# A change to a kernel

A Trainium2 kernel in Tile. Each change is traced through the code before it is run; then its result is given, and at the end why.

## The inputs

From the reference program:

~~~python
D_MODEL = 1024
BATCH = 1
SEQ = 1024
DEPTH = 1
GRID_W = 64
CTX_LEN = 256
F_GROUPS = 4
F_GROUP_DIM = 128
F_WIDTH = F_GROUPS * F_GROUP_DIM
DN_HEADS = 8
DN_HEAD_DIM = 128
DN_WIDTH = DN_HEADS * DN_HEAD_DIM
CONV_K = 3
CHUNK = 64
N_DIR = 2
IN_SPLITS = (F_WIDTH, F_WIDTH, 3 * DN_WIDTH, DN_WIDTH, N_DIR * DN_HEADS, N_DIR * DN_HEADS, D_MODEL, D_MODEL)
IN_COLS = sum(IN_SPLITS)
IN_OFFSETS = tuple(int(o) for o in np.cumsum(IN_SPLITS)[:-1])
DEEPNORM_ALPHA = (2 * DEPTH) ** 0.25
DEEPNORM_BETA = (8 * DEPTH) ** -0.25
EPS = 1e-6
kernel_name = 'hybrid_fourier_deltanet_dit'
_drawn_inputs = setup_inputs
def setup_inputs(seed: int = 0) -> dict:
    key = jax.random.key(seed)
    ks = jax.random.split(key, 17)
    f32 = jnp.float32
    def nrm(k, shape, scale):
        return jax.random.normal(k, shape, f32) * scale
    x = nrm(ks[0], (BATCH, SEQ, D_MODEL), 1.0)
    c = nrm(ks[1], (BATCH, D_MODEL), 1.0)
    ctx = nrm(ks[2], (BATCH, CTX_LEN, D_MODEL), 1.0)
    c_ctx = nrm(ks[3], (D_MODEL,), 1.0)
    w_mod = nrm(ks[4], (DEPTH, D_MODEL, 3 * D_MODEL), 0.5 * D_MODEL ** -0.5)
    b_mod = nrm(ks[5], (DEPTH, 3 * D_MODEL), 0.02)
    w_in = nrm(ks[6], (DEPTH, D_MODEL, IN_COLS), D_MODEL ** -0.5)
    conv_w = nrm(ks[7], (DEPTH, CONV_K, 3 * DN_WIDTH), CONV_K ** -0.5)
    a_log = jnp.log(jax.random.uniform(ks[8], (DEPTH, N_DIR, DN_HEADS), f32, 1.0, 16.0))
    dt = jnp.exp(jax.random.uniform(ks[9], (DEPTH, N_DIR, DN_HEADS), f32, math.log(1e-3), math.log(1e-1)))
    dt_bias = dt + jnp.log(-jnp.expm1(-dt))
    dn_norm_w = 1.0 + nrm(ks[10], (DEPTH, DN_HEAD_DIM), 0.02)
    w_dn_out = nrm(ks[11], (DEPTH, DN_WIDTH, D_MODEL), DEEPNORM_BETA * DN_WIDTH ** -0.5)
    w_fmix = nrm(ks[12], (DEPTH, F_GROUPS, F_GROUP_DIM, F_GROUP_DIM), F_GROUP_DIM ** -0.5)
    w_f_out = nrm(ks[13], (DEPTH, F_WIDTH, D_MODEL), DEEPNORM_BETA * F_WIDTH ** -0.5)
    w_out = nrm(ks[14], (DEPTH, D_MODEL, D_MODEL), DEEPNORM_BETA * D_MODEL ** -0.5)
    ln_g = 1.0 + nrm(ks[15], (DEPTH, D_MODEL), 0.02)
    ln_b = nrm(ks[16], (DEPTH, D_MODEL), 0.02)
    return {'x': x, 'c': c, 'ctx': ctx, 'c_ctx': c_ctx, 'w_mod': w_mod, 'b_mod': b_mod,
            'w_in': w_in, 'conv_w': conv_w, 'a_log': a_log, 'dt_bias': dt_bias,
            'dn_norm_w': dn_norm_w, 'w_dn_out': w_dn_out, 'w_fmix': w_fmix, 'w_f_out': w_f_out,
            'w_out': w_out, 'ln_g': ln_g, 'ln_b': ln_b}
def setup_inputs(seed=0):
    import zlib
    import numpy as np
    out = dict(_drawn_inputs(seed))
    spreads = {}
    factors = {'ctx': 8.0,
     'c_ctx': 8.0,
     'b_mod': 8.0,
     'a_log': 8.0,
     'dt_bias': 6.395,
     'dn_norm_w': 180.849,
     'ln_g': 22.608,
     'ln_b': 23.165,
     'w_fmix': 4.782,
     'w_f_out': 4.876}
    for name, (base, spread) in spreads.items():
        noise = np.random.default_rng([zlib.crc32(name.encode()), seed]).standard_normal(out[name].shape)
        drawn = base * np.exp(spread * noise) if base else spread * noise
        out[name] = jnp.asarray(drawn.astype(out[name].dtype))
    for name, factor in factors.items():
        out[name] = (out[name] * factor).astype(out[name].dtype)
    return out
~~~

## The kernel

This version passes the check below. Parts that the changes do not touch are left out, as marked.

~~~python
import itertools
from contextlib import ExitStack
import numpy as np
import concourse.bass as bass
import concourse.tile as tile
from concourse import mybir
F32 = mybir.dt.float32
F32R = mybir.dt.float32r
BF16 = mybir.dt.bfloat16
I32 = mybir.dt.int32
AF = mybir.ActivationFunctionType
ALU = mybir.AluOpType
PSUM = bass.MemoryType.PSUM
DRAM = bass.MemoryType.DRAM
P = 128
D = 1024
NT = 1024
NX = 256
KT = D // P
HEADS = 8
NCH = NT // P
NXC = NX // P
NU = NCH + NXC
GROUPS = (range(0, 4), range(4, 8), range(8, NU))
RATE = 1.5
GA, GB, EY, GATE1 = 0.3, 0.0021, 0.6, True
TAKE = (2, 2, 2, 2, 2, 1, 1, 4)
EPS = 1e-6
ALPHA = 2.0 ** 0.25
NEG = -1e30
QSCALE = 128.0 ** -0.5
BLK_FVAL, BLK_FGATE, BLK_Q, BLK_K, BLK_V, BLK_DG, BLK_RF, BLK_RD, BLK_BD = 0, 4, 8, 16, 24, 32, 40, 48, 56
class Net:
    def __init__(self, tc, es, a, out, dbg=None):
        self.tc, self.es, self.a, self.out = tc, es, a, out
        self.nc = tc.nc
        self.dbg = dbg or {}
    def pool(self, name, bufs=1, es=None, **kw):
        return (es or self.es).enter_context(self.tc.tile_pool(name=name, bufs=bufs, **kw))
    def dump(self, name, ap, idx=None):
        if name in self.dbg:
            dst = self.dbg[name]
            if idx is not None:
                dst = dst[idx]
            if ap.dtype == F32R:
                ap = ap.bitcast(F32)
            self.nc.sync.dma_start(out=dst, in_=ap)
    def rsqrt(self, pool, x, shape, tag):
        v = self.nc.vector
        y = pool.tile(shape, F32, tag=tag + "y", name=tag + "y")
        t = pool.tile(shape, F32, tag=tag + "t", name=tag + "t")
# ... lines 52 to 59 left out
        return y
    def split(self, x, hi, lo, eng=None):
        self.nc.scalar.copy(out=hi, in_=x)
        (eng or self.nc.gpsimd).tensor_tensor(out=lo, in0=x, in1=hi.bitcast(F32), op=ALU.subtract)
    def turns(self):
        self.turn = not self.turn
        return self.nc.vector if self.turn else self.nc.gpsimd
    def mm3(self, ps, lh, ll, rh, rl, first, last):
        mm = self.nc.tensor.matmul
        mm(ps, lhsT=lh, rhs=rh, start=first, stop=False)
        mm(ps, lhsT=lh, rhs=rl, start=False, stop=False)
        mm(ps, lhsT=ll, rhs=rh, start=False, stop=last)
    def constants(self):
        nc, a = self.nc, self.a
        c = self.cpool
        def parts(tile, spec):
            at, r = 0, []
            for n, pat, kw in spec:
                ap = tile[:, at:at + n]
                at += n
                r.append(ap.rearrange(pat, **kw) if pat else ap)
            return r
        di = ("p (d i) -> p d i", dict(d=2))
        self.cst = c.tile([P, a["cst"].shape[1]], F32, name="cst")
# ... lines 84 to 86 left out
        self.cst0 = self.start.tile([P, a["cst0"].shape[1]], F32, name="cst0")
# ... lines 88 to 91 left out
        self.ident_b = c.tile([P, P], BF16, name="ident_b")
        nc.vector.tensor_copy(out=self.ident_b, in_=self.ident)
        self.mask = c.tile([P, 2, P], BF16, name="mask")
        nc.vector.tensor_copy(out=self.mask, in_=mask)
        self.sel = c.tile([64, 16], F32R, name="sel")
        for r in (0, 32):
            nc.vector.tensor_copy(out=self.sel[r:r + 32], in_=self.ident[r:r + 32, r:r + 16])
    def psums(self):
        self.ps_main = self.pool("ps_main", 2, space=PSUM)
        self.ps_s = self.pool("ps_s", 4, space=PSUM)
    def main(self):
        return self.ps_main.tile([P, NT], F32, tag="main", name="main")
    def s(self):
        return self.ps_s.tile([P, 512], F32, tag="s", name="s")
    def weight(self, src, k=KT):
        raw = self.wp.tile([P, KT, P], F32, tag="wraw", name="wraw")
        hi = self.wp.tile([P, KT, P], F32R, tag="whi", name="whi")
        lo = self.wp.tile([P, KT, P], F32R, tag="wlo", name="wlo")
        self.nc.sync.dma_start(out=raw[:, :k], in_=src)
        self.split(raw[:, :k], hi[:, :k], lo[:, :k], self.turns() if self.both else None)
        return hi, lo
    def latent(self, src, rhs, k, done):
        def job(w):
            hi, lo = w
            rh, rl = rhs
            ps = self.main()
            for kt in range(k):
                for half in range(2):
                    s = slice(512 * half, 512 * half + 512)
                    self.mm3(ps[:, s], hi[:, kt], lo[:, kt], rh[:, kt, s], rl[:, kt, s], kt == 0, kt == k - 1)
                yield 1.3
            done(ps)
        return src, k, job
    def win(self, blk, done):
        return self.latent(self.a["win"][blk], (self.hh, self.hl), KT, done)
    def winx(self, blk, done):
        def job(w):
            hi, lo = w
            ps = self.s()[:, :NX]
            for kt in range(KT):
                self.mm3(ps, hi[:, kt], lo[:, kt], self.xh[:, kt], self.xl[:, kt], kt == 0, kt == KT - 1)
            yield 2.6
            done(ps)
        return self.a["win"][blk], KT, job
    def plain(self, f):
        def job(w):
            f()
            yield 0.0
        return None, 0, job
# ... lines 141 to 143 left out
        def fetch(i):
            for j in range(i, len(jobs)):
                if jobs[j][0] is not None:
                    if j not in ahead:
                        ahead[j] = self.weight(jobs[j][0], jobs[j][1])
                    return
# ... lines 150 to 155 left out
    def weave(self, lead, fill, rate):
        owed = 0.0
        for t in lead:
            owed += t * rate
            while owed > 0:
                q = next(fill, None)
                if q is None:
                    owed = float("-inf")
                    break
                owed -= q
    def pe_add(self, x, n, erow, ec):
        nc = self.nc
        ps = self.s()
        for r in range(2):
            nc.tensor.matmul(ps[64 * r:64 * r + 64], lhsT=self.ident[0:16, 2 * n + r:2 * n + r + 1].to_broadcast([16, 64]),
                             rhs=erow, start=True, stop=True)
        nc.vector.tensor_tensor(out=x[:, 0:512], in0=ps, in1=x[:, 0:512], op=ALU.add)
        nc.gpsimd.tensor_tensor(out=x[:, 512:], in0=x[:, 512:], in1=ec, op=ALU.add)
    def codes(self, pool):
        er = pool.tile([16, 512], F32, name="er")
        ec = pool.tile([P, 512], F32, name="ec")
        self.nc.scalar.dma_start(out=er, in_=self.a["er"])
        self.nc.scalar.dma_start(out=ec, in_=self.a["ec"])
        return er, ec
    def head(self, first):
        nc, a = self.nc, self.a
        v, act, gp = nc.vector, nc.scalar, nc.gpsimd
        hp = self.hpool
        self.hh = hp.tile([P, KT, NT], F32R, tag="hh", name="hh")
        self.hl = hp.tile([P, KT, NT], F32R, tag="hl", name="hl")
        self.xh = self.start.tile([P, KT, NX], F32R, name="xh")
        self.xl = self.start.tile([P, KT, NX], F32R, name="xl")
        with ExitStack() as es:
            sp = self.pool("ln", 1, es)
            t = sp.tile([P, KT, 2], F32, name="silt")
            cs = sp.tile([P, KT, 2], F32, name="cs")
# ... lines 192 to 195 left out
            xT = sp.tile([P, KT, NT + NX], F32, name="xT")
            def tiles(k, src):
                x = sp.tile([P, D], F32, tag="x", name=f"x{k}", bufs=8)
                nc.sync.dma_start(out=x, in_=src)
                return x
            def normalise(xs):
                m = len(xs)
                st = sp.tile([P, m, 2, 6], F32, tag=f"st{m}", name="st", bufs=2)
                mv = sp.tile([P, m, 2], F32, tag=f"mv{m}", name="mv", bufs=2)
# ... lines 205 to 208 left out
                ve = sp.tile([P, m], F32, tag=f"ve{m}", name="ve", bufs=2)
                v.tensor_scalar(out=ve, in0=mv[:, :, 1], scalar1=EPS, scalar2=None, op0=ALU.add)
                rs = self.rsqrt(sp, ve, [P, m], f"lnr{m}")
                nb = sp.tile([P, m], F32, tag=f"nb{m}", name="nb", bufs=2)
# ... lines 213 to 219 left out
            def transposed(xs, off):
                m = len(xs) * P
                for kt in range(KT):
                    ps = self.s()[:, :m]
                    for i, x in enumerate(xs):
                        nc.tensor.transpose(out=ps[:, i * P:(i + 1) * P], in_=x[:, kt * P:(kt + 1) * P],
                                            identity=self.ident)
                    act.copy(out=xT[:, kt, off:off + m], in_=ps)
# ... lines 228 to 230 left out
            for g in range(4):
                if g == 1:
                    ws = [self.weight(a["win"][b]) for b in first]
                for k2 in range(KT):
                    w = sp.tile([P, 512], F32, tag="wmod", name="wmod", bufs=5)
                    nc.sync.dma_start(out=w, in_=a["wm"][g][:, k2])
                    wm.append(w)
            mod = sp.tile([P, 4, 2, 2, 2], F32, name="mod")
            def modulation(g):
# ... lines 240 to 242 left out
                row = sp.tile([2, 512], F32, tag="mrow", name="mrow")
# ... lines 244 to 252 left out
            def modulate(g):
                m = mod[:, g]
                for kt in (2 * g, 2 * g + 1):
                    for s, cols, hi, lo in ((0, slice(0, NT), self.hh, self.hl), (1, slice(NT, NT + NX), self.xh, self.xl)):
                        x = xT[:, kt, cols]
                        v.tensor_scalar(out=x, in0=x, scalar1=m[:, kt % 2, 1, s:s + 1], scalar2=m[:, kt % 2, 0, s:s + 1],
                                        op0=ALU.mult, op1=ALU.add)
                        self.split(x, hi[:, kt], lo[:, kt], self.turns())
            def begin(g):
                for kt in (2 * g, 2 * g + 1):
                    for ps, (wh, wl) in zip(out, ws):
                        for half in range(2):
                            c = slice(512 * half, 512 * half + 512)
                            self.mm3(ps[:, c], wh[:, kt], wl[:, kt], self.hh[:, kt, c], self.hl[:, kt, c],
                                     kt == 0, kt == KT - 1)
# ... lines 268 to 292 left out
    def tables(self, bd, sp):
        nc = self.nc
        v, act, gp = nc.vector, nc.scalar, nc.gpsimd
        NC = NCH + NXC
# ... lines 297 to 304 left out
        t = lambda nm: sp.tile(sh, F32, name=nm)
        keep = lambda nm: g.tile(sh, F32, name=nm)
# ... lines 307 to 324 left out
        ea = sp.tile([P, 16], F32, name="ea")
# ... lines 326 to 329 left out
        G, Gl = t("G"), t("Gl")
# ... lines 331 to 342 left out
        self.grow = g.tile([64, NC * P], F32R, name="grow")
        nc.vector.memset(self.grow.bitcast(F32), 0.0)
        for c0 in range(0, NC, 4):
# ... lines 346 to 354 left out
    def conv(self, pool, ps, blk, dst, n, view=lambda x: x, bufs=4):
        v, act = self.nc.vector, self.nc.scalar
        w = lambda i: self.cw[:, blk:blk + 1, i]
        x = pool.tile([P, n], F32, tag="tmp", name="cv", bufs=bufs)
        act.mul(out=x, in_=ps, mul=w(1))
        v.scalar_tensor_tensor(out=x[:, 1:], in0=ps[:, :n - 1], scalar=w(0), in1=x[:, 1:], op0=ALU.mult, op1=ALU.add)
        v.scalar_tensor_tensor(out=x[:, :n - 1], in0=ps[:, 1:], scalar=w(2), in1=x[:, :n - 1], op0=ALU.mult, op1=ALU.add)
        t = pool.tile([P, n], F32, tag="tmp", name="th", bufs=bufs)
        act.activation(out=t, in_=x, func=AF.Tanh, scale=0.5)
        v.scalar_tensor_tensor(out=dst, in0=view(t), scalar=1.0, in1=view(x), op0=ALU.add, op1=ALU.mult)
    def silu2(self, pool, ps, tag, bufs):
        v, act = self.nc.vector, self.nc.scalar
        t = pool.tile([P, NT], F32, tag=tag, name="silu2", bufs=bufs)
        act.activation(out=t, in_=ps, func=AF.Tanh, scale=0.5)
        v.scalar_tensor_tensor(out=t, in0=t, scalar=1.0, in1=ps, op0=ALU.add, op1=ALU.mult)
        return t
    def context_jobs(self, pool):
        jobs = []
        for h in range(HEADS):
            for i, blk in enumerate((BLK_K, BLK_V)):
                def done(ps, h=h, i=i, blk=blk):
                    o = pool.tile([P, NX], F32, tag="cx", name="cx", bufs=2)
                    self.conv(pool, ps, blk + h - BLK_Q, o, NX, bufs=3)
                    self.nc.scalar.dma_start(out=self.kvx[h][:, i], in_=o)
                jobs.append(self.winx(blk + h, done))
        return jobs
    def tok(self, src, units):
        ps = self.s()
        for i, u in enumerate(units):
            self.nc.tensor.transpose(out=ps[:, i * P:(i + 1) * P], in_=src(u), identity=self.ident)
        return ps
    def norms(self, ps, units, ss):
        for i, u in enumerate(units):
            junk = self.dn.tile([P, P], F32, tag="junk", name="junk")
            self.nc.scalar.activation(out=junk, in_=ps[:, i * P:(i + 1) * P], func=AF.Square, accum_out=ss[:, u:u + 1])
    def qkv_jobs(self, h, G):
        nc, dn = self.nc, self.dn
        v, act, gp = nc.vector, nc.scalar, nc.gpsimd
        ch = lambda x: x.rearrange("p (c i) -> p c i", i=P)
        def begin():
            G.kq = dn.tile([P, NCH, 2, P], F32, tag="kq", name="kq", bufs=2)
            G.x = dn.tile([P, 2, NX], F32, tag="kvx", name="kvx", bufs=2)
            nc.scalar.dma_start(out=G.x, in_=self.kvx[h])
            G.k = lambda u: G.kq[:, u, 0] if u < NCH else G.x[:, 0, (u - NCH) * P:(u - NCH + 1) * P]
            G.q = lambda u: G.kq[:, u, 1]
            G.ss = dn.tile([P, 2, NU], F32, tag="ss", name="ss", bufs=2)
            G.vt = dn.tile([P, NU, P], F32, tag="vt", name="vt", bufs=2)
            G.small = lambda nm, shape: dn.tile(shape, F32, tag=nm, name=nm, bufs=2)
        def k_done(ps):
            begin()
            self.conv(dn, ps, 8 + h, G.kq[:, :, 0], NT, ch)
            G.ktok = dn.tile([P, NU, P], F32, tag="ktok", name="ktok")
            for us in GROUPS:
                pk = self.tok(G.k, us)
                self.norms(pk, us, G.ss[:, 0])
                n = len(us)
                v.tensor_copy(out=G.ktok[:, us[0]:us[0] + n], in_=pk[:, :n * P].rearrange("p (u e) -> p u e", u=n))
        def q_done(ps):
# ... lines 413 to 428 left out
        def v_done(ps):
            vT = dn.tile([P, NT], F32, tag="tmp", name="vT", bufs=4)
            self.conv(dn, ps, 16 + h, vT, NT)
            src = lambda u: vT[:, u * P:(u + 1) * P] if u < NCH else G.x[:, 1, (u - NCH) * P:(u - NCH + 1) * P]
            for us in GROUPS:
                pv = self.tok(src, us)
                for i, u in enumerate(us):
                    act.mul(out=G.vt[:, u], in_=pv[:, i * P:(i + 1) * P], mul=G.sv[:, u:u + 1])
        return [self.win(BLK_K + h, k_done), self.win(BLK_Q + h, q_done), self.win(BLK_V + h, v_done)]
    def deltanet(self, h, G, side):
        nc, dn = self.nc, self.dn
        v, act, gp = nc.vector, nc.scalar, nc.gpsimd
        col = lambda t, d, u: t[:, 8 * d + h, u:u + 1]
        zp = G.zp = dn.tile([P, 2, NU + NCH, P], F32, tag="zp", name="zp")
        for u0 in range(0, NU, 2):
            us = range(u0, u0 + 2)
            W = 2 if u0 < NCH else 1
            E = []
            for d in range(2):
                e = dn.tile([P, 2, P], F32, tag="E", name="E", bufs=4)
                ps = self.s()[:, :2 * P]
                nc.tensor.matmul(ps, lhsT=self.sel[:, 8 * d + h:8 * d + h + 1].to_broadcast([64, P]),
                                 rhs=self.grow[:, u0 * P:(u0 + 2) * P], start=True, stop=False)
                nc.tensor.matmul(ps, lhsT=self.ident_b, rhs=self.mask[:, d].unsqueeze(1).to_broadcast([P, 2, P]),
                                 start=False, stop=True)
                for i, u in enumerate(us):
                    act.activation(out=e[:, i], in_=ps[:, i * P:(i + 1) * P], func=AF.Exp, bias=col(self.nG, d, u))
                E.append(e)
            ps2 = self.s()
            for i, u in enumerate(us):
                ps = ps2[:, i * W * P:(i + 1) * W * P]
                nc.tensor.matmul(ps, lhsT=G.k(u), rhs=G.kq[:, u].rearrange("p a i -> p (a i)") if W == 2 else G.k(u),
                                 start=True, stop=True)
                for d in range(2):
                    o = zp[:, d, u:u + NU + 1:NU] if W == 2 else zp[:, d, u:u + 1]
                    v.scalar_tensor_tensor(out=o, in0=ps.rearrange("p (a i) -> p a i", a=W), scalar=G.c[:, d, u:u + 1],
                                           in1=E[d][:, i].unsqueeze(1).to_broadcast([P, W, P]), op0=ALU.mult, op1=ALU.mult)
            yield EY
        G.kdec = dn.tile([P, 2, NU, P], F32, tag="kdec", name="kdec")
        yield from self.inverse(G, side)
        for d in range(2):
            gp.tensor_tensor(out=G.kdec[:, d], in0=G.ktok, in1=G.ce[:, d].unsqueeze(2).to_broadcast([P, NU, P]), op=ALU.mult)
        yield from self.scan(h, G)
    def inverse(self, G, side):
        nc, dn = self.nc, self.dn
        v, act, gp = nc.vector, nc.scalar, nc.gpsimd
        mm = nc.tensor.matmul
        zp = G.zp
        Q = [slice(32 * b, 32 * b + 32) for b in range(4)]
        H = [slice(0, 64), slice(64, 128)]
        blk = lambda d, r, c: zp[r, d, :NU, c]
        C = self.C
        for b in range(4):
            act.copy(out=C[Q[b], 0:NU], in_=blk(0, Q[b], Q[b]))
            v.transpose(out=C[Q[b], NU:2 * NU], in_=blk(1, Q[b], Q[b]))
        X = dn.tile([P, 32, 32], F32, tag="X", name="X")
        turned = C.rearrange("p u c -> p c u")
        v.transpose(out=X, in_=turned)
        yield 2.5
        for l in range(30, 0, -1):
            w = 31 - l
            B = dn.tile([P, 240], F32, tag="B", name="B")[:, :w * l].rearrange("p (c r) -> p c r", r=l)
            v.tensor_tensor(out=B, in0=X[:, l + 1:, l:l + 1].to_broadcast([P, w, l]),
                            in1=X[:, l:l + 1, :l].to_broadcast([P, w, l]), op=ALU.mult)
            v.tensor_tensor(out=X[:, l + 1:, :l], in0=X[:, l + 1:, :l], in1=B, op=ALU.subtract)
            next(side, None)
            yield GA + GB * w * l
        v.memset(X.rearrange("p c r -> p (c r)")[:, ::33], -1.0)
        v.transpose(out=turned, in_=X)
        Ct = dn.tile([P, 2 * NU, 32], F32, tag="Ct", name="Ct")
        flat = lambda x: x.rearrange("p u i -> p (u i)")
        v.transpose(out=flat(Ct), in_=flat(C[:, :2 * NU]))
        V = lambda d, r, u: C[r, u] if d == 0 else Ct[r, NU + u]
        Vt = lambda d, r, u: Ct[r, u] if d == 0 else C[r, NU + u]
        for b in range(4):
            act.copy(out=blk(0, Q[b], Q[b]), in_=C[Q[b], 0:NU])
            act.copy(out=blk(1, Q[b], Q[b]), in_=Ct[Q[b], NU:])
        yield 4.0
        y1, y2 = self.s()[:, :32 * NU], self.s()[:, :32 * NU]
        Y = dn.tile([P, 32, 32], F32, tag="X", name="Y")[:, :NU]
        pairs = ((0, 0, 1), (0, 2, 3), (1, 1, 0), (1, 3, 2))
        for u in range(NU):
            for d, i, j in pairs:
                mm(y1[Q[j], 32 * u:32 * u + 32], lhsT=zp[Q[i], d, u, Q[j]], rhs=Vt(d, Q[i], u), start=True, stop=True)
        act.copy(out=Y, in_=y1.rearrange("p (u i) -> p u i", u=NU))
        yield 0.6
        for u in range(NU):
            for d, i, j in pairs:
                mm(y2[Q[i], 32 * u:32 * u + 32], lhsT=Y[Q[j], u], rhs=V(d, Q[j], u), start=True, stop=True)
        y2v = y2.rearrange("p (u i) -> p u i", u=NU)
        for d, i, j in pairs:
            act.copy(out=blk(d, Q[i], Q[j]), in_=y2v[Q[i]])
        T = self.T64
        gp.tensor_copy(out=T[Q[0], :, 0:32], in_=Ct[Q[0], 0:NU])
        gp.tensor_copy(out=T[Q[1], :, 32:64], in_=Ct[Q[1], 0:NU])
        gp.tensor_copy(out=T[Q[2], :, 0:32], in_=C[Q[2], NU:2 * NU])
        gp.tensor_copy(out=T[Q[3], :, 32:64], in_=C[Q[3], NU:2 * NU])
        v.transpose(out=T[Q[1], :, 0:32], in_=blk(0, Q[0], Q[1]))
        v.transpose(out=T[Q[2], :, 32:64], in_=blk(1, Q[3], Q[2]))
        yield 2.0
        pairs = ((0, 0, 1), (1, 1, 0))
        for us in (range(0, 8), range(8, NU)):
            n, u0 = len(us), us[0]
            y1, y2 = self.s()[:, :64 * n], self.s()[:, :64 * n]
            Y = dn.tile([P, 32, 32], F32, tag="X", name="Y")[:, :16].rearrange("p (u a) i -> p u (a i)", a=2)[:, :n]
            for u in us:
                for d, i, j in pairs:
                    o = 64 * (u - u0)
                    mm(y1[H[j], o:o + 64], lhsT=zp[H[i], d, u, H[j]], rhs=T[H[i], u], start=True, stop=True)
            act.copy(out=Y, in_=y1.rearrange("p (u i) -> p u i", u=n))
            yield 0.6
            for u in us:
                for d, i, j in pairs:
                    o = 64 * (u - u0)
                    mm(y2[H[i], o:o + 64], lhsT=Y[H[j], u - u0], rhs=zp[H[j], d, u, H[j]], start=True, stop=True)
            y2v = y2.rearrange("p (u i) -> p u i", u=n)
            for d, i, j in pairs:
                act.copy(out=zp[H[i], d, u0:u0 + n, H[j]], in_=y2v[H[i]])
            yield 0.6
    def scan(self, h, G):
        nc, dn = self.nc, self.dn
        v, act = nc.vector, nc.scalar
        mm = nc.tensor.matmul
        zp = G.zp
        col = lambda t, d, u: t[:, 8 * d + h, u:u + 1]
        acc = G.acc = dn.tile([P, NCH, P], F32, tag="acc", name="acc")
        S = [dn.tile([P, P], F32, tag=f"S{d}", name=f"S{d}") for d in range(2)]
        seen = set()
        for t in range(NU):
            us = [(NCH + t, NU - 1 - t) if t < NXC else (t - NXC, NU - 1 - t)][0]
            new, last = t == 0, t == NU - 1
            R = {}
            for d, u in enumerate(us):
                if new:
                    R[d] = G.vt[:, u]
                    continue
                ps = self.s()[:, :P]
                mm(ps, lhsT=G.k(u), rhs=S[d], start=True, stop=True)
                R[d] = dn.tile([P, P], F32, tag="R", name="R", bufs=4)
                v.scalar_tensor_tensor(out=R[d], in0=ps, scalar=col(self.eG, d, u), in1=G.vt[:, u],
                                       op0=ALU.mult, op1=ALU.subtract)
            yield 0.4
            qs = {}
            if t >= NXC:
                qs2 = self.s()
                for d, u in enumerate(us):
                    qs[d] = qs2[:, d * P:(d + 1) * P]
                    mm(qs[d], lhsT=G.q(u), rhs=S[d], start=True, stop=True)
            y = {}
            for d, u in enumerate(us):
                ps = self.s()[:, :P]
                mm(ps, lhsT=zp[:, d, u], rhs=R[d], start=True, stop=True)
                y[d] = zp[:, d, u]
                act.mul(out=y[d], in_=ps, mul=-1.0) if new else act.copy(out=y[d], in_=ps)
            for d, u in enumerate(us):
                if d not in qs:
                    continue
                if u not in seen:
                    act.mul(out=acc[:, u], in_=qs[d], mul=col(self.eG, d, u))
                else:
                    v.scalar_tensor_tensor(out=acc[:, u], in0=qs[d], scalar=col(self.eG, d, u), in1=acc[:, u],
                                           op0=ALU.mult, op1=ALU.add)
            yield 0.4
            if not last:
                for d, u in enumerate(us):
                    ps = self.s()[:, :P]
                    mm(ps, lhsT=G.kdec[:, d, u], rhs=y[d], start=True, stop=True)
                    if new:
                        v.tensor_copy(out=S[d], in_=ps)
                    else:
                        v.scalar_tensor_tensor(out=S[d], in0=S[d], scalar=col(self.egl, d, u), in1=ps,
                                               op0=ALU.mult, op1=ALU.add)
            for d, u in enumerate(us):
                if t < NXC:
                    continue
                if u in seen:
                    ps = self.s()[:, :P]
                    for e in range(2):
                        mm(ps, lhsT=zp[:, e, NU + u], rhs=zp[:, e, u], start=e == 0, stop=e == 1)
                    v.tensor_tensor(out=acc[:, u], in0=ps, in1=acc[:, u], op=ALU.add)
                seen.add(u)
            yield 0.4
        self.dump("oraw", acc, h)
    def finish(self, h, G):
        nc, dn, acc = self.nc, self.dn, G.acc
        v, act = nc.vector, nc.scalar
        so, s2 = G.small("so", [P, NCH]), G.small("s2", [P, NCH])
        for u in range(NCH):
            junk = dn.tile([P, P], F32, tag="junk", name="junk")
            act.activation(out=junk, in_=acc[:, u], func=AF.Square, accum_out=so[:, u:u + 1])
            if u % 2:
                yield
        v.tensor_tensor(out=s2, in0=G.sq, in1=G.sq, op=ALU.mult)
        v.scalar_tensor_tensor(out=so, in0=so, scalar=1.0 / P, in1=s2, op0=ALU.mult, op1=ALU.mult)
        v.tensor_scalar(out=so, in0=so, scalar1=EPS, scalar2=None, op0=ALU.add)
        yield
        f = self.rsqrt(dn, so, [P, NCH], "orms")
        v.scalar_tensor_tensor(out=f, in0=G.sq, scalar=0.5, in1=f, op0=ALU.mult, op1=ALU.mult)
        yield
        for u in range(NCH):
            act.mul(out=acc[:, u], in_=acc[:, u], mul=f[:, u:u + 1])
            if u % 2:
                yield
        og = G.gate
        for us in GROUPS[:2]:
            ps = self.tok(lambda u: acc[:, u], us)
            s = slice(us[0] * P, us[0] * P + 512)
            v.scalar_tensor_tensor(out=og[:, s], in0=ps, scalar=self.nw, in1=og[:, s], op0=ALU.mult, op1=ALU.mult)
            yield
        nc.sync.dma_start(out=self.og[h], in_=og)
        self.dump("og", og, h)
    def fourier_jobs(self, sp):
        nc, a = self.nc, self.a
        v, act, gp = nc.vector, nc.scalar, nc.gpsimd
        tab = sp.tile([P, 4, 2, 257], F32, name="tab")
        nc.scalar.dma_start(out=tab, in_=a["ftab"])
        row = sp.tile([1, 257], F32, name="frow")
        nc.scalar.dma_start(out=row, in_=a["frow"])
        wf = sp.tile([P, 4, P], F32, tag="fxe", name="wfm")
        nc.scalar.dma_start(out=wf, in_=a["wfm"])
        cwg = sp.tile([P, 4, 2, P], F32, name="cwg")
        fh = sp.tile([P, 4, NT], F32R, name="fh")
        fl = sp.tile([P, 4, NT], F32R, name="fl")
        gates = {}
        def mixers():
            for g in range(4):
                for t in range(2):
                    ps = self.s()[:, :P]
                    nc.tensor.matmul(ps, lhsT=self.dft[:, t], rhs=wf[:, g], start=True, stop=True)
                    v.tensor_copy(out=cwg[:, g, t], in_=ps)
        def mix(g, ps):
            u = sp.tile([P, NT], F32, tag="fu", name="fu", bufs=2)
            act.copy(out=u, in_=ps)
            xe = sp.tile([P, 513], F32, tag="fxe", name="fxe")
            xo = sp.tile([P, 512], F32, tag="fxo", name="fxo")
            gp.tensor_copy(out=xe[:, 0:1], in_=u[:, 0:1])
            gp.tensor_copy(out=xe[:, 512:513], in_=u[:, 512:513])
            gp.memset(xo[:, 0:1], 0.0)
            v.tensor_tensor(out=xe[:, 1:512], in0=u[:, 1:512], in1=u[:, 1023:512:-1], op=ALU.add)
            v.tensor_tensor(out=xo[:, 1:512], in0=u[:, 1:512], in1=u[:, 1023:512:-1], op=ALU.subtract)
            f = sp.tile([P, 4, 257], F32, tag="ff", name="ff")
            v.tensor_tensor(out=f[:, 0, 0:256], in0=xe[:, 0:256], in1=xe[:, 512:256:-1], op=ALU.add)
            gp.tensor_copy(out=f[:, 0, 256:257], in_=xe[:, 256:257])
            gp.tensor_tensor(out=f[:, 1, 0:256], in0=xe[:, 0:256], in1=xe[:, 512:256:-1], op=ALU.subtract)
            gp.tensor_copy(out=f[:, 2, 0:1], in_=xo[:, 0:1])
            v.tensor_tensor(out=f[:, 2, 1:256], in0=xo[:, 1:256], in1=xo[:, 511:256:-1], op=ALU.subtract)
            v.tensor_tensor(out=f[:, 3, 0:255], in0=xo[:, 1:256], in1=xo[:, 511:256:-1], op=ALU.add)
            gp.tensor_copy(out=f[:, 3, 255:256], in_=xo[:, 256:257])
            ab = sp.tile([P, 4, 2, P], F32, tag="fab", name="fab")
            for s in range(4):
                ps = self.s()[:, :2 * P]
                for j in range(2):
                    nc.tensor.matmul(ps[:, j * P:(j + 1) * P], lhsT=f[:, s, j * P:(j + 1) * P],
                                     rhs=cwg[:, g, s // 2], start=True, stop=True)
                act.copy(out=ab[:, s], in_=ps.rearrange("p (j e) -> p j e", j=2))
            arow = sp.tile([1, P], F32, tag="arow", name="arow")
            ps = self.s()[:, :P]
            nc.tensor.matmul(ps[0:1], lhsT=f[:, 0, 256:257], rhs=cwg[:, g, 0], start=True, stop=True)
            v.tensor_copy(out=arow, in_=ps[0:1])
            y = sp.tile([P, NT], F32, tag="fy", name="fy")
            for par in range(2):
                n = 256 if par else 257
                pp, pq = self.s()[:, :n], self.s()[:, :256]
                for j in range(2):
                    nc.tensor.matmul(pp, lhsT=ab[:, par, j], rhs=tab[:, par, j, :n], start=j == 0, stop=par == 1 and j == 1)
                if not par:
                    nc.tensor.matmul(pp, lhsT=arow, rhs=row, start=False, stop=True)
                for j in range(2):
                    nc.tensor.matmul(pq, lhsT=ab[:, 2 + par, j], rhs=tab[:, 2 + par, j, :256], start=j == 0, stop=j == 1)
                qs = sp.tile([P, 256], F32, tag="fq", name="fq")
                act.copy(out=qs, in_=pq)
                if par:
                    v.tensor_tensor(out=y[:, 1:512:2], in0=pp, in1=qs, op=ALU.subtract)
                    v.tensor_tensor(out=y[:, 1023:512:-2], in0=pp, in1=qs, op=ALU.add)
                else:
                    v.tensor_tensor(out=y[:, 0:512:2], in0=pp[:, :256], in1=qs, op=ALU.subtract)
                    v.tensor_copy(out=y[:, 512:513], in_=pp[:, 256:257])
                    v.tensor_tensor(out=y[:, 1022:512:-2], in0=pp[:, 1:256], in1=qs[:, 1:], op=ALU.add)
            gp.tensor_tensor(out=y, in0=y, in1=gates.pop(g), op=ALU.mult)
            self.dump("fy", y, g)
            self.split(y, fh[:, g], fl[:, g])
        def gate(g, ps):
            gates[g] = self.silu2(sp, ps, "fg", 2)
        def out(nb, ps):
            t = sp.tile([P, NT], F32, tag="fg", name="yf", bufs=2)
            act.copy(out=t, in_=ps)
            nc.scalar.dma_start(out=self.yf[nb], in_=t)
        jobs = [self.plain(mixers)]
        for g in range(4):
            if g:
                jobs.append(self.win(BLK_FGATE + g, lambda ps, g=g: gate(g, ps)))
            jobs.append(self.win(BLK_FVAL + g, lambda ps, g=g: mix(g, ps)))
        outs = [self.latent(a["wfo"][nb], (fh, fl), 4, lambda ps, nb=nb: out(nb, ps)) for nb in range(KT)]
        return jobs, outs, gate
    def gate_job(self, h, G):
        def done(ps):
            G.gate = self.silu2(self.dn, ps, "gate", 1)
        return self.win(BLK_DG + h, done)
    def merge_jobs(self, n):
        v, act = self.nc.vector, self.nc.scalar
        def rf(ps):
            t = self.dn.tile([P, NT], F32, tag="tmp", name="rf", bufs=4)
            y = self.dn.tile([P, NT], F32, tag="tmp", name="rfy", bufs=4)
            self.nc.sync.dma_start(out=y, in_=self.yf[n])
            act.activation(out=t, in_=ps, func=AF.Tanh, scale=0.5)
            v.scalar_tensor_tensor(out=y, in0=t, scalar=1.0, in1=y, op0=ALU.add, op1=ALU.mult)
            self.nc.sync.dma_start(out=self.af[n], in_=y)
        def rd(ps):
            t = self.dn.tile([P, NT], F32, tag="tmp", name="rd", bufs=4)
            act.activation(out=t, in_=ps, func=AF.Tanh, scale=0.5)
            self.nc.sync.dma_start(out=self.td[n], in_=t)
        return [self.win(BLK_RF + n, rf), self.win(BLK_RD + n, rd)]
    def gate_rows(self, sp):
        nc, a = self.nc, self.a
        v, act = nc.vector, nc.scalar
        t = sp.tile([P, KT], F32, name="gt")
        acc = sp.tile([P, D], F32, tag="fg", name="gacc", bufs=2)
        g = sp.tile([P, D], F32, tag="fg", name="gx", bufs=2)
        ones = sp.tile([P, P], F32, name="ones")
# ... lines 748 to 751 left out
        brow = sp.tile([1, D], F32, tag="fy", name="brow")
        nc.scalar.dma_start(out=brow, in_=a["bg"])
        for kt in range(KT):
            w = self.wp.tile([P, D], F32, tag="wraw", name="wgate")
# ... lines 756 to 766 left out
    def heads_out(self):
        a = self.a
        oh = self.oh = self.hpool.tile([P, KT, NT], F32R, tag="hh", name="oh")
        ol = self.ol = self.hpool.tile([P, KT, NT], F32R, tag="hl", name="ol")
        self.wd = [self.weight(a["wdo"][nb]) for nb in range(2)]
        self.pd = [self.main() for _ in range(2)]
        for i in range(HEADS - 1):
            self.split(self._load(self.wp, "wraw", self.og[i], 2), oh[:, i], ol[:, i], self.turns())
            for nb in range(2):
                self.out_step(nb, i)
                yield 1.3
    def out_step(self, nb, kt):
        hi, lo = self.wd[nb]
        for half in range(2):
            s = slice(512 * half, 512 * half + 512)
            self.mm3(self.pd[nb][:, s], hi[:, kt], lo[:, kt], self.oh[:, kt, s], self.ol[:, kt, s], kt == 0, kt == KT - 1)
    def tail(self):
        nc, a = self.nc, self.a
        v, act, gp = nc.vector, nc.scalar, nc.gpsimd
        self.both = True
        with ExitStack() as es:
            sp = self.pool("z", 1, es)
            zh = [sp.tile([P, NT], F32R, name=f"zh{k}") for k in range(KT)]
            zl = [sp.tile([P, NT], F32R, name=f"zl{k}") for k in range(KT)]
            i = HEADS - 1
            self.split(self._load(self.wp, "wraw", self.og[i], 2), self.oh[:, i], self.ol[:, i], v)
            def merged(nb, ps):
                af = self._load(sp, "t", self.af[nb], 4)
                td = self._load(sp, "t", self.td[nb], 4)
                v.scalar_tensor_tensor(out=td, in0=td, scalar=1.0, in1=ps, op0=ALU.add, op1=ALU.mult)
                gp.tensor_tensor(out=td, in0=af, in1=td, op=ALU.add)
                self.split(td, zh[nb], zl[nb], v)
            for nb in range(2):
# ... lines 800 to 804 left out
            wh = self.hpool.tile([P, KT, D], F32R, tag="hh", name="wh")
            wl = self.hpool.tile([P, KT, D], F32R, tag="hl", name="wl")
            for kt in range(KT):
                self.split(self._load(self.wp, "wraw", a["wo"][kt], 2), wh[:, kt], wl[:, kt], self.turns())
            lng = sp.tile([P, D], F32, name="lng")
            lnb = sp.tile([P, D], F32, name="lnb")
            gx = sp.tile([P, D], F32, name="gx")
# ... lines 812 to 814 left out
            er, ec = self.codes(sp)
            halves = [slice(0, 512), slice(512, D)]
            for i in range(NCH):
                x = self._load(sp, "t", a["x"][i], 4)
                self.pe_add(x, i, er, ec)
                ps = self.main()
                tk = slice(i * P, (i + 1) * P)
                steps = [(kt, s) for kt in range(KT) for s in range(2)]
                if i >= 2:
# ... lines 824 to 827 left out
                y = self.wp.tile([P, D], F32, tag="wraw", name="yr")
                st = sp.tile([P, 2, 6], F32, tag="st", name="st", bufs=2)
                mv = sp.tile([P, 2], F32, tag="mv", name="mv", bufs=2)
# ... lines 831 to 835 left out
                ve = sp.tile([P, 1], F32, tag="ve", name="ve", bufs=2)
                v.tensor_scalar(out=ve, in0=mv[:, 1:2], scalar1=EPS, scalar2=None, op0=ALU.add)
                rs = self.rsqrt(sp, ve, [P, 1], "fin")
                for c in halves:
                    v.scalar_tensor_tensor(out=y[:, c], in0=y[:, c], scalar=mv[:, 0:1], in1=lng[:, c],
                                           op0=ALU.subtract, op1=ALU.mult)
                for c in halves:
                    v.scalar_tensor_tensor(out=y[:, c], in0=y[:, c], scalar=rs, in1=lnb[:, c],
                                           op0=ALU.mult, op1=ALU.add)
                    nc.sync.dma_start(out=self.out[i][:, c], in_=y[:, c])
    def _load(self, pool, tag, src, bufs):
        t = pool.tile([P, D], F32, tag=tag, name=tag, bufs=bufs)
        self.nc.sync.dma_start(out=t, in_=src)
        return t
    def run(self):
        dram = self.pool("scratch", 1, space=DRAM)
        scratch = lambda nm, n, sh=(P, NT): [dram.tile(list(sh), F32, name=f"{nm}{i}") for i in range(n)]
        self.og, self.yf, self.td, self.af = scratch("og", 8), scratch("yf", 8), scratch("td", 8), scratch("af", 8)
        self.kvx = scratch("kvx", 8, (P, 2, NX))
        self.gx = dram.tile([P, D], F32, name="gx")
        self.both, self.turn = True, False
        self.psums()
        self.cpool = self.pool("const")
# ... lines 859 to 861 left out
        with ExitStack() as es:
# ... lines 863 to 865 left out
            with ExitStack() as e2:
                sp = self.pool("four", 1, e2)
                four, outs, gate = self.fourier_jobs(sp)
                bd = sp.tile([32, NU * P], F32, tag="ff", name="bd")
                self.nc.scalar.copy(out=bd[:, :NT], in_=pbd[:32])
                gate(0, pfg)
                last = self.winx(BLK_BD, lambda ps: self.nc.scalar.copy(out=bd[:, NT:], in_=ps[:32]))
                for _ in self.stream([last]):
                    pass
                fill = self.stream(self.context_jobs(sp) + four + [self.plain(lambda: self.gate_rows(sp))] + outs)
                self.weave(self.tables(bd, sp), fill, 1.0)
                for _ in fill:
                    pass
            self.both = False
        with ExitStack() as es:
            self.dn = self.pool("dn", 1, es)
            self.T64 = self.dn.tile([P, NU, 64], F32, name="T64")
            self.nc.gpsimd.memset(self.T64, 0.0)
            self.C = self.dn.tile([P, 32, 32], F32, name="C")
            self.nc.gpsimd.memset(self.C, 0.0)
            Gs = [Head() for _ in range(HEADS)]
            for _ in self.stream(self.qkv_jobs(0, Gs[0])):
                pass
            merges = [j for n in range(KT) for j in self.merge_jobs(n)]
            side = iter(())
            for h in range(HEADS):
# ... lines 892 to 894 left out
                if h + 1 < HEADS:
                    q = self.qkv_jobs(h + 1, Gs[h + 1])
                    jobs = jobs + [self.gate_job(h, Gs[h])] + q if GATE1 else jobs+q[:1]+ [self.gate_job(h, Gs[h])] + q[1:]
                else:
                    jobs += [self.gate_job(h, Gs[h])]
                fill = self.stream(jobs)
                if h + 1 == HEADS:
                    fill = itertools.chain(fill, self.heads_out())
                self.weave(self.deltanet(h, Gs[h], side), fill, RATE)
                for _ in side:
                    pass
# ... lines 906 to 913 left out
def body(tc, a, out, dbg=None):
    with ExitStack() as es:
        Net(tc, es, a, out, dbg).run()
def constants():
# ... lines 918 to 945 left out
    return cst, cst0, ftab, frow, enc(16), np.tile(enc(64), (2, 1))
# ... lines 947 to 970 left out
def kernel(**inputs):
    import concourse.bacc as bacc
    from concourse.bass_utils import run_bass_kernel_spmd
    arrays = pack(**inputs)
    nc = bacc.Bacc("TRN2", target_bir_lowering=False, num_devices=1)
    a = {k: nc.dram_tensor("in_" + k, v.shape, F32, kind="ExternalInput").ap() for k, v in arrays.items()}
    out = nc.dram_tensor("out_x", (NCH, P, D), F32, kind="ExternalOutput").ap()
    with tile.TileContext(nc) as tc:
        body(tc, a, out)
    r = run_bass_kernel_spmd(nc, [{"in_" + k: v for k, v in arrays.items()}], core_ids=[0])
    return r.results[0]["out_x"].reshape(1, NT, D)
~~~

## The check

Each version is built for the chip and then run in the instruction-level simulator with its race detector on. The run must end, and the outputs must be finite and agree with the reference within bounds. A version can fail by a data race, a semaphore race, a deadlock, NaN or inf, wrong values, a read of memory that it has not written, or a refusal by the build. The simulator fills memory that was never written with NaN and refuses most reads of bytes that still belong to an earlier tile. Tile gives a tile its slot at its first write; tiles of one tag take their slots in the order in which the code first writes them, while other ready work may be reordered; a deadlock over slots is found when the kernel is built. The race detector takes semaphore waits and drains, with what follows from them, as order. Queue order serves between TensorE's matmuls and transposes, except in the row-tile case below; on another engine it does not order a compute instruction's write after an earlier compute instruction's read, whatever the distance. It also counts as data races, when nothing orders them, two engines on one PSUM bank and 32-partition quadrant, reads included; two matmuls from different row tiles of one tiling mode into one bank and quadrant; and two Pool instructions in which different Q7 cores both read or both write the same 16 partitions, the cores being counted from each operand's start partition. A wait on an engine's compute instruction covers its earlier compute instructions. Most reads of SBUF or PSUM bytes last written under another tensor's name are refused, padding included.

## Change 1, to the kernel above

~~~diff
--- before.py
+++ after.py
@@ -22,8 +22,10 @@
 NXC = NX // P
 NU = NCH + NXC
 GROUPS = (range(0, 4), range(4, 8), range(8, NU))
-RATE = 1.5
+RATE = 1.4
 GA, GB, EY, GATE1 = 0.3, 0.0021, 0.6, True
+CY, M1, M2, M3, M4, M5, SY = 1.3, 1.0, 0.6, 1.3, 0.6, 0.6, 0.4
+CUTS = {6: (0, 6), 10: (6, 10)}
 TAKE = (2, 2, 2, 2, 2, 1, 1, 4)
 EPS = 1e-6
 ALPHA = 2.0 ** 0.25
@@ -463,36 +465,47 @@
                     o = zp[:, d, u:u + NU + 1:NU] if W == 2 else zp[:, d, u:u + 1]
                     v.scalar_tensor_tensor(out=o, in0=ps.rearrange("p (a i) -> p a i", a=W), scalar=G.c[:, d, u:u + 1],
                                            in1=E[d][:, i].unsqueeze(1).to_broadcast([P, W, P]), op0=ALU.mult, op1=ALU.mult)
+            if u0 + 2 in CUTS:
+                self.collect(G, *CUTS[u0 + 2])
             yield EY
         G.kdec = dn.tile([P, 2, NU, P], F32, tag="kdec", name="kdec")
         yield from self.inverse(G, side)
         for d in range(2):
             gp.tensor_tensor(out=G.kdec[:, d], in0=G.ktok, in1=G.ce[:, d].unsqueeze(2).to_broadcast([P, NU, P]), op=ALU.mult)
         yield from self.scan(h, G)
+    def collect(self, G, lo, hi):
+        v, act, C = self.nc.vector, self.nc.scalar, self.C
+        for b in range(4):
+            r = slice(32 * b, 32 * b + 32)
+            act.copy(out=C[r, lo:hi], in_=G.zp[r, 0, lo:hi, r])
+            v.transpose(out=C[r, NU + lo:NU + hi], in_=G.zp[r, 1, lo:hi, r])
     def inverse(self, G, side):
         nc, dn = self.nc, self.dn
         v, act, gp = nc.vector, nc.scalar, nc.gpsimd
         mm = nc.tensor.matmul
-        zp = G.zp
+        zp, C = G.zp, self.C
         Q = [slice(32 * b, 32 * b + 32) for b in range(4)]
         H = [slice(0, 64), slice(64, 128)]
         blk = lambda d, r, c: zp[r, d, :NU, c]
-        C = self.C
-        for b in range(4):
-            act.copy(out=C[Q[b], 0:NU], in_=blk(0, Q[b], Q[b]))
-            v.transpose(out=C[Q[b], NU:2 * NU], in_=blk(1, Q[b], Q[b]))
         X = dn.tile([P, 32, 32], F32, tag="X", name="X")
         turned = C.rearrange("p u c -> p c u")
         v.transpose(out=X, in_=turned)
-        yield 2.5
+        yield CY
         for l in range(30, 0, -1):
-            w = 31 - l
-            B = dn.tile([P, 240], F32, tag="B", name="B")[:, :w * l].rearrange("p (c r) -> p c r", r=l)
-            v.tensor_tensor(out=B, in0=X[:, l + 1:, l:l + 1].to_broadcast([P, w, l]),
-                            in1=X[:, l:l + 1, :l].to_broadcast([P, w, l]), op=ALU.mult)
-            v.tensor_tensor(out=X[:, l + 1:, :l], in0=X[:, l + 1:, :l], in1=B, op=ALU.subtract)
+            sets = []
+            for par in range(2):
+                c0 = l + 1 + (l + 1 + par) % 2
+                w = len(range(c0, 32, 2))
+                if w:
+                    B = dn.tile([P, 128], F32, tag="B", name="B", bufs=2)[:, :w * l].rearrange("p (c r) -> p c r", r=l)
+                    sets.append((B, c0, w))
+            for B, c0, w in sets:
+                v.tensor_tensor(out=B, in0=X[:, c0::2, l:l + 1].to_broadcast([P, w, l]),
+                                in1=X[:, l:l + 1, :l].to_broadcast([P, w, l]), op=ALU.mult)
+            for B, c0, w in sets:
+                v.tensor_tensor(out=X[:, c0::2, :l], in0=X[:, c0::2, :l], in1=B, op=ALU.subtract)
             next(side, None)
-            yield GA + GB * w * l
+            yield GA + GB * (31 - l) * l
         v.memset(X.rearrange("p c r -> p (c r)")[:, ::33], -1.0)
         v.transpose(out=turned, in_=X)
         Ct = dn.tile([P, 2 * NU, 32], F32, tag="Ct", name="Ct")
@@ -500,10 +513,12 @@
         v.transpose(out=flat(Ct), in_=flat(C[:, :2 * NU]))
         V = lambda d, r, u: C[r, u] if d == 0 else Ct[r, NU + u]
         Vt = lambda d, r, u: Ct[r, u] if d == 0 else C[r, NU + u]
-        for b in range(4):
-            act.copy(out=blk(0, Q[b], Q[b]), in_=C[Q[b], 0:NU])
-            act.copy(out=blk(1, Q[b], Q[b]), in_=Ct[Q[b], NU:])
-        yield 4.0
+        T = self.T64
+        gp.tensor_copy(out=T[Q[2], :, 0:32], in_=C[Q[2], NU:2 * NU])
+        gp.tensor_copy(out=T[Q[3], :, 32:64], in_=C[Q[3], NU:2 * NU])
+        gp.tensor_copy(out=T[Q[0], :, 0:32], in_=Ct[Q[0], 0:NU])
+        gp.tensor_copy(out=T[Q[1], :, 32:64], in_=Ct[Q[1], 0:NU])
+        yield M1
         y1, y2 = self.s()[:, :32 * NU], self.s()[:, :32 * NU]
         Y = dn.tile([P, 32, 32], F32, tag="X", name="Y")[:, :NU]
         pairs = ((0, 0, 1), (0, 2, 3), (1, 1, 0), (1, 3, 2))
@@ -511,21 +526,19 @@
             for d, i, j in pairs:
                 mm(y1[Q[j], 32 * u:32 * u + 32], lhsT=zp[Q[i], d, u, Q[j]], rhs=Vt(d, Q[i], u), start=True, stop=True)
         act.copy(out=Y, in_=y1.rearrange("p (u i) -> p u i", u=NU))
-        yield 0.6
+        for b in range(4):
+            v.tensor_copy(out=blk(0, Q[b], Q[b]), in_=C[Q[b], 0:NU])
+            act.copy(out=blk(1, Q[b], Q[b]), in_=Ct[Q[b], NU:])
+        yield M2
         for u in range(NU):
             for d, i, j in pairs:
                 mm(y2[Q[i], 32 * u:32 * u + 32], lhsT=Y[Q[j], u], rhs=V(d, Q[j], u), start=True, stop=True)
         y2v = y2.rearrange("p (u i) -> p u i", u=NU)
+        v.transpose(out=T[Q[1], :, 0:32], in_=y2v[Q[0]])
+        v.transpose(out=T[Q[2], :, 32:64], in_=y2v[Q[3]])
         for d, i, j in pairs:
             act.copy(out=blk(d, Q[i], Q[j]), in_=y2v[Q[i]])
-        T = self.T64
-        gp.tensor_copy(out=T[Q[0], :, 0:32], in_=Ct[Q[0], 0:NU])
-        gp.tensor_copy(out=T[Q[1], :, 32:64], in_=Ct[Q[1], 0:NU])
-        gp.tensor_copy(out=T[Q[2], :, 0:32], in_=C[Q[2], NU:2 * NU])
-        gp.tensor_copy(out=T[Q[3], :, 32:64], in_=C[Q[3], NU:2 * NU])
-        v.transpose(out=T[Q[1], :, 0:32], in_=blk(0, Q[0], Q[1]))
-        v.transpose(out=T[Q[2], :, 32:64], in_=blk(1, Q[3], Q[2]))
-        yield 2.0
+        yield M3
         pairs = ((0, 0, 1), (1, 1, 0))
         for us in (range(0, 8), range(8, NU)):
             n, u0 = len(us), us[0]
@@ -536,7 +549,7 @@
                     o = 64 * (u - u0)
                     mm(y1[H[j], o:o + 64], lhsT=zp[H[i], d, u, H[j]], rhs=T[H[i], u], start=True, stop=True)
             act.copy(out=Y, in_=y1.rearrange("p (u i) -> p u i", u=n))
-            yield 0.6
+            yield M4
             for u in us:
                 for d, i, j in pairs:
                     o = 64 * (u - u0)
@@ -544,7 +557,7 @@
             y2v = y2.rearrange("p (u i) -> p u i", u=n)
             for d, i, j in pairs:
                 act.copy(out=zp[H[i], d, u0:u0 + n, H[j]], in_=y2v[H[i]])
-            yield 0.6
+            yield M5
     def scan(self, h, G):
         nc, dn = self.nc, self.dn
         v, act = nc.vector, nc.scalar
@@ -567,7 +580,7 @@
                 R[d] = dn.tile([P, P], F32, tag="R", name="R", bufs=4)
                 v.scalar_tensor_tensor(out=R[d], in0=ps, scalar=col(self.eG, d, u), in1=G.vt[:, u],
                                        op0=ALU.mult, op1=ALU.subtract)
-            yield 0.4
+            yield SY
             qs = {}
             if t >= NXC:
                 qs2 = self.s()
@@ -588,7 +601,7 @@
                 else:
                     v.scalar_tensor_tensor(out=acc[:, u], in0=qs[d], scalar=col(self.eG, d, u), in1=acc[:, u],
                                            op0=ALU.mult, op1=ALU.add)
-            yield 0.4
+            yield SY
             if not last:
                 for d, u in enumerate(us):
                     ps = self.s()[:, :P]
@@ -607,7 +620,7 @@
                         mm(ps, lhsT=zp[:, e, NU + u], rhs=zp[:, e, u], start=e == 0, stop=e == 1)
                     v.tensor_tensor(out=acc[:, u], in0=ps, in1=acc[:, u], op=ALU.add)
                 seen.add(u)
-            yield 0.4
+            yield SY
         self.dump("oraw", acc, h)
     def finish(self, h, G):
         nc, dn, acc = self.nc, self.dn, G.acc
~~~

### Trace

1. The diff, hunk by hunk.
- Constants: `RATE` 1.4, new yield weights, `CUTS = {6: (0, 6), 10: (6, 10)}`. These move where `weave` inserts fill jobs.
- `deltanet`: calls `collect` inside the `u0` loop. `collect` writes `C[r, lo:hi]` (ScalarE) and `C[r, NU+lo:NU+hi]` (VectorE) from diagonal blocks of `zp`.
- `inverse` start: the old gather into `C` is removed.
- Elimination loop: split by column parity; tag `B` becomes `[P,128]`, `bufs=2`.
- The four GpSimd copies into `T64` move before the `y1` matmuls, in the order Q2, Q3, Q0, Q1.
- The write-back of diagonal blocks into `zp` moves after the `y1` matmuls; `d=0` goes to VectorE.
- Two `v.transpose` into `T64` now read PSUM `y2v` instead of `zp`.
- `scan`: `0.4` becomes `SY = 0.4`.

2. `collect` coverage. `u0` runs 0, 2, 4, 6, 8, so `u0 + 2` is 2, 4, 6, 8, 10. At `u0=4` units 0..5 of `zp` are written for both `d`, and `collect(G,0,6)` reads 0:6. At `u0=8` (W=1) units 8 and 9 are written by `zp[:, d, u:u + 1]`, and `collect(G,6,10)` reads 6:10. Written: `C[:,0:6]`, `C[:,6:10]`, `C[:,10:16]`, `C[:,16:20]`, the same 0:20 as before. Columns 20:32 come from `gpsimd.memset(self.C, 0.0)` and later from `v.transpose(out=turned, in_=X)`.

3. Shape of the `collect` transpose: in `[32, 6, 32]`, out `[32, 6, 32]`, both starting at partition 32b; each unit is one 32×32 block, which is the VectorE transpose unit. Does the earlier write into `C` overtake the previous head's reads? Those reads (matmul `V`/`Vt`, GpSimd copies, write-back) are on the one tile `C`, traced earlier, so Tile's tracking gives WAR waits. Values are those of the old gather.

4. Parity split, `c0 = l + 1 + (l + 1 + par) % 2`.
- l=30: par 0 gives c0=32, w=0, skipped; par 1 gives c0=31, w=1, w·l=30.
- l=29: par 0 c0=30, w=1; par 1 c0=31, w=1.
- l=16: par 0 c0=18, w=7, 112; par 1 c0=17, w=8, 128.
- l=15: par 0 c0=16, w=8, 120; par 1 c0=17, w=8, 120.
- l=14: par 1 c0=15, w=9, 126. l=17: c0=18, w=7, 119. l=18: c0=19, w=7, 126. l=12: c0=13, w=10, 120. l=13: c0=14, w=9, 117.
- l=1: c0=2, w=15; c0=3, w=15.
The maximum is 128, which fits `[P, 128]` exactly. Even and odd columns together are l+1..31.

5. Values of the split. Both multiplies read `X[:, c, l]` and `X[:, l, :l]`; the subtracts write `X[:, c>l, :l]`, which neither multiply of the step reads. The result equals the old one. Slots: two `B` tiles live per step and two slots; the next step's first `B` waits on the first subtract, which is traced earlier on the same engine. No cycle from these lines. Space: 2×512 = 1024 bytes against 960; growth of 64 bytes per partition, and the pool total cannot be formed. `side` comes from `finish`, which uses tag `s` PSUM and tags other than `B`.

6. GpSimd copies into `T`. Do neighbours share a Q7 core group wrongly? Each copy has input and output on the same 32 partitions, so counted from the start partition cores 0 and 1 serve it. The four copies write disjoint quadrants and read disjoint quadrants: Q2, Q3 of `C`, Q0, Q1 of `Ct`. No two touch the same 16 partitions. Neighbouring GpSimd work includes `split` of full 128-partition weight tiles: other tensors, but counted from partition 0 different Q7 cores serve the partitions of the Q1, Q2 and Q3 copies, so those pairs need order too. The earlier head's TensorE reads of `T` are ordered by tile WAR. `C` and `Ct` are final after `v.transpose(out=turned…)` and `v.transpose(out=flat(Ct)…)`, both before the copies.

7. Moved write-back. The `y1` matmuls read `zp[Q[i], d, u, Q[j]]` with i≠j and `Vt` from `C`/`Ct`; none reads a diagonal block. The first reader of diagonals is `rhs=zp[H[j], d, u, H[j]]` in the 64-stage, after the write-back. `v.tensor_copy` has one SBUF input, same quadrant in and out: legal. Its VectorE neighbours touch `Ct` and `T`, ordered by Tile where they overlap.

8. New PSUM transposes. Old source `blk(0,Q0,Q1)` was copied from `y2v[Q[0]]` (pair 0,0,1), and `blk(1,Q3,Q2)` from `y2v[Q[3]]` (pair 1,3,2). The data is identical. VectorE may read PSUM, fp32, one PSUM input. Input `[32,10,32]` at partition 0 goes to partition 32, and from 96 to 64, the same quadrant moves as before. Whether the transpose form accepts a PSUM source the Trainium skill does not say; it lists only the SBUF path. This stays an open build risk.

9. Bank conflict on `y2`? VectorE reads quadrants 0 and 3 of the bank; ScalarE then reads quadrants 0, 2, 1, 3. Two engines on one bank and quadrant count as a race, reads included. Both accesses are on one PSUM tile, and Tile serializes same-bank pairs of two engines within a tensor, so `act.copy` waits on the transposes. The transposes wait on the `y2` matmuls as readers. Closed by that tracker, which is the mechanism the kernel needs elsewhere, as in `k_done`.

10. Row tiles. `y2` matmuls write quadrant i from row tile j, pairs give distinct output quadrants, and within one quadrant the row tile is constant. Those lines are unchanged.

11. Weave and PSUM slots. Tag `s` has four slots. `y1, y2` are allocated before the `y1` matmuls; `y2` takes its slot at its first write, after `yield M2`. Fill that runs `tok` writes and drains its `s` tiles inside one `done` call, so each is released by readers traced before later writers. New weights alter which fill step lands at which yield: lead total drops (CY 1.3 from 2.5, M1 1.0 from 4.0, M3 1.3 from 2.0, rate 1.4), so fill advances more slowly.

12. Does slower or different fill break a single-slot tag? `ktok` (one slot) of head h+1 is written in `k_done`, while head h's last read is the `kdec` multiply after `inverse`. Slower fill traces `k_done` later, which eases this. `gate` (one slot) of head h needs `finish(h-1)`'s store, traced through `side` during elimination; the lead weight before elimination shrinks from 3+2.5 to 3+1.3, while the gate job needs 10.4 of fill, so `done` lands later relative to `side` than before. The draining of leftover fill and the job list are in left-out lines of `run` and `stream`; not guessed.

13. Removed block: the old gather's waits on `zp` writers pass to `collect`; the old `T` transposes' waits on ScalarE copies are replaced by waits on the matmuls. Nothing else relied on them.

14. Weighing. No certain fault appears in the printed lines. The riskiest new access is `v.transpose(out=T[Q[1], :, 0:32], in_=y2v[Q[0]])` beside `act.copy(..., in_=y2v[Q[i]])`, closed by Tile's same-tile bank serialization; next come a refusal of the PSUM-source transpose and a slot deadlock from the new weave. The version is expected to pass.

Verdict before the run: it passes the check (chance of passing: 77 in 100).

### Result

The version passed the check.

## Why change 1 passed

A near version failed with a data race:

~~~text
PsumBankConflict: PSUM bank conflict (core 0): PE WRITE(s_3418) and the earlier PE WRITE(s_3418) both use PSUM bank 6, partitions 64-95, and nothing orders them: the earlier instruction is PE instruction #1749 and engine PE is only synchronized with PE instructions through #1746. PSUM collision: two Tensor Engine matmuls from different row tiles (stationary operands at SBUF partitions 0 and 32, tiling mode 32x64) write the same PSUM bank quadrant (partitions 64-127 and 64-127) without ordering. The PE array runs different row tiles of one tiling mode concurrently; on trn2 this is NRT error 1004 (PSUM_COLLISION) at 4 or more fp32 columns per matmul and silently wrong sums at 1-2 columns.
[cut]
~~~

From that version to this one:

~~~diff
--- before.py
+++ after.py
@@ -514,4 +514,9 @@
         V = lambda d, r, u: C[r, u] if d == 0 else Ct[r, NU + u]
         Vt = lambda d, r, u: Ct[r, u] if d == 0 else C[r, NU + u]
+        T = self.T64
+        gp.tensor_copy(out=T[Q[2], :, 0:32], in_=C[Q[2], NU:2 * NU])
+        gp.tensor_copy(out=T[Q[3], :, 32:64], in_=C[Q[3], NU:2 * NU])
+        gp.tensor_copy(out=T[Q[0], :, 0:32], in_=Ct[Q[0], 0:NU])
+        gp.tensor_copy(out=T[Q[1], :, 32:64], in_=Ct[Q[1], 0:NU])
         yield M1
         y1, y2 = self.s()[:, :32 * NU], self.s()[:, :32 * NU]
@@ -529,8 +534,7 @@
             for d, i, j in pairs:
                 mm(y2[Q[i], 32 * u:32 * u + 32], lhsT=Y[Q[j], u], rhs=V(d, Q[j], u), start=True, stop=True)
-        T = dn.tile([P, NU * 32], F32, tag="T", name="T")
-        v.transpose(out=T[Q[1]], in_=y2[Q[0]])
-        v.transpose(out=T[Q[2]], in_=y2[Q[3]])
         y2v = y2.rearrange("p (u i) -> p u i", u=NU)
+        v.transpose(out=T[Q[1], :, 0:32], in_=y2v[Q[0]])
+        v.transpose(out=T[Q[2], :, 32:64], in_=y2v[Q[3]])
         for d, i, j in pairs:
             act.copy(out=blk(d, Q[i], Q[j]), in_=y2v[Q[i]])
@@ -544,10 +548,5 @@
                 for d, i, j in pairs:
                     o = 64 * (u - u0)
-                    near, far = (Q[0], Q[1]) if d == 0 else (Q[3], Q[2])
-                    a, b = (o, o + 32) if d == 0 else (o + 32, o)
-                    t = T[far, 32 * u:32 * u + 32]
-                    mm(y1[H[j], a:a + 32], lhsT=zp[near, d, u, H[j]], rhs=Vt(d, near, u), start=True, stop=False)
-                    mm(y1[H[j], a:a + 32], lhsT=zp[far, d, u, H[j]], rhs=t, start=False, stop=True)
-                    mm(y1[H[j], b:b + 32], lhsT=zp[far, d, u, H[j]], rhs=Vt(d, far, u), start=True, stop=True)
+                    mm(y1[H[j], o:o + 64], lhsT=zp[H[i], d, u, H[j]], rhs=T[H[i], u], start=True, stop=True)
             act.copy(out=Y, in_=y1.rearrange("p (u i) -> p u i", u=n))
             yield M4
@@ -894,4 +893,6 @@
         with ExitStack() as es:
             self.dn = self.pool("dn", 1, es)
+            self.T64 = self.dn.tile([P, NU, 64], F32, name="T64")
+            self.nc.gpsimd.memset(self.T64, 0.0)
             self.C = self.dn.tile([P, 32, 32], F32, name="C")
             self.nc.gpsimd.memset(self.C, 0.0)
~~~

The most exposed place is the 64-wide stage of `inverse`, where two 32-row blocks must be contracted into one PSUM output. The change keeps `mm(y1[H[j], o:o + 64], lhsT=zp[H[i], d, u, H[j]], rhs=T[H[i], u], start=True, stop=True)`. With pairs (0,0,1) and (1,1,0), partitions 64-127 are written only from the row tile at 0 and partitions 0-63 only from the row tile at 64. Each quadrant of the bank sees one row tile. The assembled `T64` makes this possible: four GpSimd copies, two transposes from `y2v`, and the `memset` for the two zero blocks.

The near version dropped `T64` and issued three 32-row matmuls. For `d == 0`, `lhsT=zp[near, d, u, H[j]]` starts at partition 0 and `lhsT=zp[far, d, u, H[j]]` at 32, and both write `y1[H[1]]`. That matches the message: stationary operands at partitions 0 and 32, tiling mode 32x64, partitions 64-127. The message gives an id only for the earlier matmul, #1749 (#1746 is the last instruction with which PE is synchronized), so it does not say which `near` and `far` matmuls of `d == 0` form the pair.

The rule comes from the message: different row tiles of one tiling mode run concurrently, so queue order does not separate their writes to one bank and quadrant. The Trainium skill, "PSUM — Partial Sum Buffer", agrees and reports error 1004 on trn2 for it.

The trace in hindsight. Steps 8 and 9 covered the riskiest new access: the transposes from `y2v` carry the old data, and Tile orders them against `act.copy` on the same tile. Step 10 applied the row-tile rule to the 32-row `y2` matmuls only. The 64-row matmuls, which the near version broke, were unchanged and went unexamined.

The result settles three doubts for the build and the simulator: the PSUM-source transpose is accepted, no bank race is reported on `y2`, and the new weave gives no slot deadlock. The PSUM-source transpose on a chip is not run. Step 12 rested partly on left-out lines of `run` and `stream`; step 5 could not form the pool total.

To carry over. When a change restructures matmuls with fewer than 128 contraction rows into a shared PSUM tile, list for each output quadrant the start partition of every `lhsT` that writes it. Two different starts in one tiling mode on one bank and quadrant need order between them (a wait or an explicit drain), or a change that removes the pair, such as separate banks or a staged operand like `T64` that makes them one matmul.
